# A change to a kernel

A Trainium2 kernel in raw Bass. Each change is traced through the code before it is run; then its result is given, and at the end why.

## The inputs

From the reference program:

~~~python
D_MODEL = 1024
BATCH = 1
SEQ = 1024
DEPTH = 2
DEC_BATCH = 8
DEC_SEQ = 4
PAST_LEN = 2048
PAGE_SIZE = 128
HEAD_DIM = 64
A_HEADS = 4
A_KV_HEADS = 2
IDX_HEADS = 4
IDX_DIM = 64
TOPK_MAX = 256
Q_BLOCK = 128
B_HEADS = 4
B_DK = 64
B_DV = 64
C_HEADS = 4
C_PATTERNS = ((128, 1), (512, 4), (2048, 16))
C_MAX_WINDOW = 2048
D_HEADS = 4
RET_DECAY_BASE = 5.0
ROPE_BASE = 10000.0
LIN_CHUNK = 64
N_BUCKETS = 32
MAX_DISTANCE = 2048
D_FF = -(-8 * D_MODEL // (3 * 256)) * 256
EPS = 1e-6
NEG_BIG = -1e30
F_FLOOR = 1e-30
D_IN = sum(w for _, w in IN_SPLITS)
MIX_WIDTH = (A_HEADS + C_HEADS + D_HEADS) * HEAD_DIM + B_HEADS * B_DV
kernel_name = 'hymba_style_dsa_hgrn2_dilated_retention_step'
F32 = jnp.float32
_drawn_inputs = setup_inputs
def setup_inputs(seed: int = 0) -> dict:
    key = jax.random.key(seed)
    ks = jax.random.split(key, 20)
    n_pages = PAST_LEN // PAGE_SIZE
    n_used = DEC_BATCH * n_pages
    n_pool = n_used + (n_used + 3) // 4
    c_buf = min(C_MAX_WINDOW, PAST_LEN)
    nrm = lambda k, shape, s: s * jax.random.normal(k, shape, F32)
    page_table = jax.random.permutation(ks[7], n_pool)[:n_used].reshape(DEC_BATCH, n_pages).astype(jnp.int32)
    return {
        'x_prompt': nrm(ks[0], (BATCH, SEQ, D_MODEL), 1.0),
        'x_sample': nrm(ks[1], (DEC_BATCH, DEC_SEQ, D_MODEL), 1.0),
        'cache_a_kv': nrm(ks[2], (DEPTH, n_pool, PAGE_SIZE, 2, A_KV_HEADS, HEAD_DIM), 1.0),
        'cache_a_kidx': nrm(ks[3], (DEPTH, n_pool, PAGE_SIZE, IDX_DIM), 1.0),
        'cache_c_kv': nrm(ks[4], (DEPTH, DEC_BATCH, c_buf, 2, C_HEADS, HEAD_DIM), 1.0),
        'state_hgrn': nrm(ks[5], (DEPTH, DEC_BATCH, B_HEADS, B_DK, B_DV), 1.0),
        'state_ret': nrm(ks[6], (DEPTH, DEC_BATCH, D_HEADS, HEAD_DIM, HEAD_DIM), 1.0),
        'page_table': page_table,
        'norm_mix': 1.0 + nrm(ks[8], (DEPTH, D_MODEL), 0.05),
        'w_in': nrm(ks[9], (DEPTH, D_MODEL, D_IN), D_MODEL ** -0.5),
        'hgrn_lb_logits': nrm(ks[10], (DEPTH, B_HEADS * B_DK), 1.0),
        'hgrn_norm': 1.0 + nrm(ks[11], (DEPTH, B_DV), 0.05),
        'rel_bias': nrm(ks[12], (N_BUCKETS, A_HEADS + C_HEADS), 0.1),
        'w_out': nrm(ks[13], (DEPTH, MIX_WIDTH, D_MODEL), MIX_WIDTH ** -0.5),
        'norm_ffn': 1.0 + nrm(ks[14], (DEPTH, D_MODEL), 0.05),
        'w_gate': nrm(ks[15], (DEPTH, D_MODEL, D_FF), D_MODEL ** -0.5),
        'w_up': nrm(ks[16], (DEPTH, D_MODEL, D_FF), D_MODEL ** -0.5),
        'w_down': nrm(ks[17], (DEPTH, D_FF, D_MODEL), D_FF ** -0.5),
        'norm_final': 1.0 + nrm(ks[18], (D_MODEL,), 0.05),
    }
def setup_inputs(seed=0):
    import zlib
    import numpy as np
    out = dict(_drawn_inputs(seed))
    spreads = {}
    factors = {'rel_bias': 4.374}
    for name, (base, spread) in spreads.items():
        noise = np.random.default_rng([zlib.crc32(name.encode()), seed]).standard_normal(out[name].shape)
        drawn = base * np.exp(spread * noise) if base else spread * noise
        out[name] = jnp.asarray(drawn.astype(out[name].dtype))
    for name, factor in factors.items():
        out[name] = (out[name] * factor).astype(out[name].dtype)
    return out
~~~

## The kernel

This version passes the check below. Parts that the changes do not touch are left out, as marked.

~~~python
from contextlib import ExitStack
import math
import numpy as np
import concourse.bass as bass
from concourse import mybir
F32 = mybir.dt.float32
F32R = mybir.dt.float32r
BF16 = mybir.dt.bfloat16
U32 = mybir.dt.uint32
I32 = mybir.dt.int32
ALU = mybir.AluOpType
ACT = mybir.ActivationFunctionType
AX = mybir.AxisListType.X
P = 128
D = 1024
DEPTH = 2
SEQ = 1024
NB, NT = 8, 4
NS = NB * NT
TT = SEQ + NS
KR = D // P
NCH, CW = 3, TT // 3
TILES = SEQ // P
PAST, PAGE, NPAGE, POOL = 2048, 128, 16, 160
E = 64
# ... lines 26 to 36 left out
NSLOT = 4
J_A, J_B, J_CV, J_C, J_D, J_OUT, J_GU = 0, 7, 15, 17, 21, 29, 37
PART = 6
# ... lines 40 to 46 left out
C_ONES, C_BD = _take(P), _take(P)
# ... lines 48 to 51 left out
C_EBD = _take(2 * 16)
# ... lines 53 to 61 left out
XO, MIX, AQ, AV, BI, CR, CV, SC, SS, QZA, WORK = (
    0, 8448, 16896, 20064, 21252, 23556, 27780, 30084, 35332, 34308, 37412)
SQ, ACC, VAR = (33664, 8448), (35776, 10560), (33664, 11616)
# ... lines 65 to 76 left out
QF, KG, TB, ATT_B, ATT_D = AQ, AQ + 2 * TT, WKEY, 12672, AQ
ZB, ZI = AQ, MIX + 6 * TT
XPART = [0, 3, 5, 7, KR]
TW = [0, 528, 264, 128, 64, 32, 16, 8]
KT = SC
ST, SIN, VB, KTS, ATS = KT + 2048, KT + 3072, KT + 4096, KT + 6144, KT + 6400
DILB, QZC, OSC = SC + 2816, [SC + 1280, SC + 1984], [AQ + 4 * CK, AQ + 4 * CK + 256]
# ... lines 84 to 89 left out
STAGE = [10496, 34308, 34308 + 9 * P]
STAGED = [0, 0, 1, 2, 1, 2, 1, 2]
# ... lines 92 to 99 left out
def build(nc, xT, wjobs, gains, consts, bits_u, ropet, decays, onehot, linemask, relb, lblog, ptab,
# ... lines 101 to 103 left out
    with ctx:
        def sb(name, shape, dt=F32, stack=ctx):
            return stack.enter_context(nc.sbuf_tensor(name, shape, dt))
        with ExitStack() as once:
            Hn = sb("Hn", [P, KR, TT], F32, once)
            WS = sb("WS", [P, NSLOT, SLOT], F32, once)
            U = sb("U", [P, WORK], F32, once)
        HnR = sb("HnR", [P, KR, TT], F32R)
        WSR = sb("WSR", [P, NSLOT, SLOT], F32R)
        sb("U_0", [P, HNH])
        HNHR = sb("HNHR", [P, KR, TT], F32R)
        HDHR = sb("HDHR", [P, PART * TT], F32R)
        HDLR = sb("HDLR", [P, PART * TT], F32R)
        WHR = sb("WHR", [P, NSLOT, 1024], F32R)
        sb("U_1", [P, WORK - SIL])
        X = U[:, XO:XO + KR * TT].rearrange("p (r t) -> p r t", t=TT)
# ... lines 120 to 129 left out
        PS = ctx.enter_context(nc.psum_tensor("PS", [P, 8, 512], F32))
        PSF = PS[:, :, :].rearrange("p b n -> p (b n)")
# ... lines 132 to 145 left out
        iq_in = {n: ctx.enter_context(nc.semaphore(f"iq_in{n}")) for n in range(4, NB)}
# ... lines 147 to 159 left out
        w_in = [ctx.enter_context(nc.semaphore(f"w_in{i}")) for i in range(NSLOT)]
        layer_sems = []
        def sem(name):
            s = ctx.enter_context(nc.semaphore(name))
            layer_sems.append(s)
            return s
        nrm_sq, nrm_acc, nrm_sum, nrm_inv, nrm_done = map(
            sem, ("nrm_sq", "nrm_acc", "nrm_sum", "nrm_inv", "nrm_done"))
        pj_ps, pj_ev = sem("pj_ps"), sem("pj_ev")
        pd_ps, pd_ev, pd_in, pd_rot, pd_val, pd_gate = (
            sem(f"pd_{q}") for q in ("ps", "ev", "in", "rot", "val", "gate"))
        pd_st = [sem(f"pd_st{i}") for i in range(3)]
        out_dma, x_out, x_in = sem("out_dma"), sem("x_out"), sem("x_in")
        sc_ps, sc_relu, sc_acc = sem("sc_ps"), sem("sc_relu"), sem("sc_acc")
        iqz0, iqz = sem("iqz0"), sem("iqz")
        ik_in = [sem(f"ik_in{i}") for i in range(4)]
        ss_ps, ss_relu, ss_wsel, ss_sum, ss_done = map(sem, ("ss_ps", "ss_relu", "ss_wsel", "ss_sum", "ss_done"))
        bi_in = [sem("bi_in0"), sem("bi_in1")]
        at_qk, at_add, at_exp, at_rc, at_tr, at_pt, at_pv, at_rb, at_mix = map(
            sem, ("at_qk", "at_add", "at_exp", "at_rc", "at_tr", "at_pt", "at_pv", "at_rb", "at_mix"))
        qz0, qz = sem("qz0"), sem("qz")
        kp_in = [sem("kp_in0"), sem("kp_in1"), sem("kp_in2")]
        vp_in = [sem("vp_in0"), sem("vp_in1"), sem("vp_in2")]
        cb_in = [sem(f"cb_in{i}") for i in range(4)]
# ... lines 184 to 189 stand in the diff
        g_qf, g_z, g_att, g_msk, g_msa, g_sat = map(
            sem, ("g_qf", "g_z", "g_att", "g_msk", "g_msa", "g_sat"))
        g_ready, g_tr, g_kn, g_kv, g_s, g_in, g_vb = map(
            sem, ("g_ready", "g_tr", "g_kn", "g_kv", "g_s", "g_in", "g_vb"))
        g_sin, g_skv, g_sst, g_o, g_sq, g_mean, g_cen, g_inv, g_gate, g_mix = map(
            sem, ("g_sin", "g_skv", "g_sst", "g_o", "g_sq", "g_mean", "g_cen", "g_inv", "g_gate", "g_mix"))
        gu_ps, gu_silu, gu_h = sem("gu_ps"), sem("gu_silu"), sem("gu_h")
        w_split, dn_ps, dn_add = sem("w_split"), sem("dn_ps"), sem("dn_add")
        sbias_in = sem("sbias_in")
        def cst(c, n):
            return CT[:, c:c + n]
        ident = cst(C_ID, P)
        def rows(base, n):
            return U[:, base:base + n * TT].rearrange("p (r t) -> p r t", t=TT)
        aq, iq, br, cr = rows(AQ, 3), rows(IQ, 3), rows(BR, 6), rows(CR, 4)
# ... lines 205 to 207 left out
        dr, zd, gate_d = Hn[:, 0:4, :], Hn[:, 4:8, :], Hn[:, 4:6, :]
        ndv = U[:, NDV:NDV + 2048].rearrange("p (i c) -> p i c", c=256)
        vown = (nbi[0:NS, 8, :], U[0:NS, DOWN:DOWN + 256])
        mixall = rows(MIX, KR)
        mixa, mixb, mixc, mixd = (mixall[:, 2 * m:2 * m + 2, :] for m in range(4))
# ... lines 213 to 228 left out
        LB, OML, EPSC = sm[:, 83:85], sm[:, 85:87], sm[:, 90:91]
# ... lines 230 to 233 left out
        NRM = ((nrm_sq, nrm_acc, nrm_sum, nrm_inv, 0), (nrm_sq, nrm_acc, nrm_sum, nrm_inv, 1),
               (first_sq, first_acc, first_sum, first_inv, 0))
        NRM_AT = (0, 1, 1)
        GFIN = GN[:, 2 * KR * DEPTH:2 * KR * DEPTH + KR]
        def slot(j, n):
# ... lines 239 to 247 stand in the diff
        proj = []
        for r in range(3):
            proj.append((J_A + r, "T", iq[:, r, :], 128))
# ... lines 251 to 284 left out
        UNITS = [(0, i) for i in range(TILES)] + [(1, i) for i in reversed(range(TILES))]
        GROUPS = [(u, hh, g) for u, (_, i) in enumerate(UNITS) for hh in range(2) for g in range((i + 4) // 4)]
        NU, NG = len(UNITS), len(GROUPS)
# ... lines 288 to 298 left out
        def att_units(k):
            at = (ATT_B, ATT_D)[k]
# ... lines 301 to 305 left out
        blk = [f0]
# ... lines 307 to 316 left out
        def pages(eng, L, pool_ap, dst, done, n, part=0):
# ... lines 318 to 320 left out
            for p in range(NPAGE):
                o = dst + p * PAGE
                eng.dma_start(U[part:part + pool_ap.shape[1], o:o + PAGE],
                              pool_ap[bass.ds(places[p] + L * POOL, 1)].rearrange("a p n -> (a p) n")
                              ).then_inc(done, 16)
        @block.gpsimd
        def _(pool):
# ... lines 328 to 331 left out
            with pool.Fori(0, DEPTH) as L:
                def load(j, n, used):
                    pool.wait_ge(*slot_used(used))
                    pool.dma_start(slot(j % NJOBS, n), wjobs[bass.ds(L * NJOBS + j, 1), :, 0:n].rearrange(
                        "a p n -> (a p) n")).then_inc(w_in[j % NJOBS % NSLOT], 16)
# ... lines 337 to 343 left out
                    pages(pool, L, v_pool, KB[n % 3], vq_in[n], n)
                def index_keys(n):
                    if n == 7:
# ... lines 347 to 353 stand in the diff
                    elif j == J_D + 4:
                        keys(3)
                        keys(5)
                    elif j == J_D + 5:
                        keys(7)
                    elif j == J_D + 6:
                        values(0)
                    elif j == J_D + 7:
                        values(3)
                        values(5)
                    elif j == J_OUT:
                        values(7)
                    load(j, job_floats(j), j - NSLOT)
                for i in range(NSLOT):
                    load(NJOBS + i, job_floats(i), max(j for j in range(NJOBS) if j % NSLOT == i))
# ... lines 369 to 375 left out
        def _(sp):
            sp.dma_start(PT[:, :], ptab).then_inc(ptab_in, 16)
            for i in range(4):
                part = slice(XPART[i], XPART[i + 1])
                sp.dma_start(X[:, part, :], xT[:, part, :]).then_inc(x_ld[i], 16)
            sp.wait_ge(ptab_in, 16)
            with sp.Fori(0, DEPTH) as L:
# ... lines 383 to 386 left out
                def store(dst, src):
                    sp.dma_start(dst, src).then_inc(out_dma, 16)
                    outs[0] += 1
                def bias_tiles(k, p):
                    for hh, h in enumerate(PAIRS[k][p]):
                        o = BIAS[k][p] + hh * SEQ
                        sp.dma_start(U[:, o:o + SEQ], btile[4 * k + h]).then_inc(bi_in[p], 16)
# ... lines 394 to 433 left out
                bias_tiles(0, 1)
                def cached(pool_ap, n, dst):
                    sp.dma_start(dst, pool_ap[bass.ds(L * NB + n, 1)].rearrange("a p n -> (a p) n")).then_inc(cb_in[n % 4], 16)
# ... lines 437 to 443 left out
                sp.wait_ge(as_k, NB + 4)
                for n in range(4, NB):
                    cached(ckT, n, held(n))
                sp.wait_ge(at_mix, NU)
                sp.dma_start(U[:, SIN:SIN + 1024], lay(sh)).then_inc(st_in, 16)
# ... lines 449 to 458 stand in the diff
                sp.dma_start(U[:, SIN_T:SIN_T + TT], ropet[:, TT:2 * TT]).then_inc(tab_in, 16)
# ... lines 460 to 466 stand in the diff
                for n in range(4, NB):
                    cached(cv, n, U[:, VC[n - 4]:VC[n - 4] + 2 * CK])
                sp.wait_ge(out_dma, 144)
                sp.wait_ge(at_mix, 2 * NU)
                sp.dma_start(U[:, SIN:SIN + 1024], lay(sr)).then_inc(st_in, 16)
                sp.dma_start(U[0:NS, DOWN:DOWN + 256].rearrange("p (r c) -> p r c", r=2), dval[0:NS, :, 8 * P:9 * P]
                             ).then_inc(pd_val, 16)
                sp.wait_ge(as_v, 2 * NB)
                sp.wait_ge(g_ready, 2)
                for r in range(2):
                    sp.dma_start(ndv[:, :, r * P:(r + 1) * P],
                                 dval[:, r, 0:8 * P].rearrange("p (i c) -> p i c", c=P)).then_inc(pd_val, 16)
                sp.wait_ge(as_mix, 2)
                sp.dma_start(X[:, 0:4, :], xres[:, 0:4, :]).then_inc(x_in, 16)
                sp.wait_ge(g_sat, 2)
                sp.dma_start(gate_d, dtok[:, 4:6, :]).then_inc(pd_gate, 16)
                sp.wait_ge(g_mix, 1)
                sp.dma_start(X[:, 4:8, :], xres[:, 4:8, :]).then_inc(x_in, 16)
                sp.wait_ge(g_sst, 2)
# ... lines 486 to 493 left out
            sp.dma_start(yT, Hn[:, :, :]).then_inc(out_dma, 16)
            sp.wait_ge(out_dma, 16)
        @block.tensor
        def _(pe):
# ... lines 498 to 503 left out
            def norm_sums(which):
                _, acc, done, _, base = NRM[which]
# ... lines 506 to 782 left out
            def gla(k, steps):
# ... lines 784 to 805 left out
                def products(r):
                    for c in range(TILES):
                        for a in range(2):
                            h = a + 2 * r
                            m = mm(PS[a * 64:a * 64 + 64, 5 - r, c * 64:(c + 1) * 64],
                                   klt[:, r, c, a * 64:a * 64 + 64], nbd[:, c, h * 64:(h + 1) * 64],
                                   start=True, stop=True, skip_group_check=True)
                    m.then_inc(g_kv, 1)
# ... lines 814 to 856 left out
                if k == 0:
                    pe.wait_ge(g_z, 14)
                pe.wait_ge(g_kn, 3 * k + 1)
# ... lines 860 to 864 left out
                pe.wait_ge(g_kn, 3 * k + 2)
# ... lines 866 to 868 left out
                m.then_inc(g_tr, 1)
# ... lines 870 to 876 left out
                for n in range(NB):
                    for h in range(H):
                        a, r = (h % 2) * 64, h // 2
                        so = SIN + n * P + r * 64
                        m = mm(PS[a:a + 64, 6, r * NS + n * NT:r * NS + (n + 1) * NT], U[a:a + 64, so:so + 64],
                               qe[a:a + 64, r, SEQ + n * NT:SEQ + (n + 1) * NT], start=False, stop=True,
                               skip_group_check=True)
                m.then_inc(g_sin, 1)
                pe.wait_ge(g_s, k + 1)
                for c in range(1, TILES):
# ... lines 887 to 890 left out
                m.then_inc(g_in, 1)
                pe.wait_ge(g_kn, 3 * k + 3)
                pe.wait_ge(g_vb, k + 1)
                for h in range(H):
                    a, r = (h % 2) * 64, h // 2
# ... lines 896 to 914 stand in the diff
                        pe.wait_ge(nrm_done, ready + k // 4 + 1)
                    mm(out, w(k)[0], x(k)[0], start=k == 0, stop=False)
                for k in range(n):
# ... lines 918 to 920 left out
                return i
            def halves(j):
                hi = WHR[:, j % NSLOT, :]
# ... lines 924 to 946 stand in the diff
                    for c in range(NCH):
                        t = 3 * r + c
                        if r == 0:
                            pe.wait_ge(dn_add, f * (3 * KR) + (3 * KR - 3 if c == 0 else 3 * KR))
                        pe.wait_ge(gu_h, f * (3 * PART) + t + 1)
                        def x(k):
                            return HNHR[:, k, c * CW:(c + 1) * CW], HnR[:, k, c * CW:(c + 1) * CW]
                        for b, j in enumerate((jg, ju)):
                            if c == 0:
                                pe.wait_ge(w_split, f * PJ + 2 * r + b + 1)
                            i = split_products(PS[:, 2 * (t % 3) + b, 0:CW], halves(j), x, KR,
                                               2 * NCH + 2 * c if r == 0 and b == 0 else None)
# ... lines 959 to 972 left out
            with pe.Fori(0, DEPTH) as L:
# ... lines 974 to 986 left out
                sample_a(L)
                pe.wait_ge(as_mix, 1)
                attend(0, qa, ka, lambda h, j: na[:, j, (h // 2) * 64:(h // 2) * 64 + 64])
# ... lines 990 to 996 stand in the diff
                def kc(h, o, w):
                    a = (h % 2) * 64
                    return cr[a:a + 64, 2 + h // 2, o:o + w]
                attend(1, qc, kc, lambda h, j: ncv[:, j, h * 64:(h + 1) * 64])
# ... lines 1001 to 1008 stand in the diff
                    ffn_part(f, PART)
                ffn_part(NPART, LASTR)
                norm_sums(1)
# ... lines 1012 to 1015 left out
        def _(act):
            def copy(out, in_):
                return act.activation(out, in_, ACT.Copy)
            def table(f, n):
                act.activation(sm[:, 152 + n:153 + n], EPSC, f)
# ... lines 1021 to 1025 left out
            def norm_squares(which, ready):
                sq, acc, _, _, base = NRM[which]
                at, tot = SQ[NRM_AT[which]], ACC[NRM_AT[which]]
                for m in range(KR):
                    if m < KR - 1:
# ... lines 1031 to 1034 left out
                        act.activation(U[:, o:o + TT], X[:, m, :], ACT.Square).then_inc(sq, 1)
                        continue
                    act.wait_ge(acc, 9 * base + m - 2)
                    for c in range(NCH):
                        ready(3 * m + c + 1)
                        o = at + (m % 2) * TT + c * CW
                        act.activation(U[:, o:o + CW], X[:, m, c * CW:(c + 1) * CW], ACT.Square).then_inc(sq, 1)
            def norm_inverse(which):
                _, _, done, inv, base = NRM[which]
                o = VAR[NRM_AT[which]]
                table(ACT.Ln, which)
                for c in range(NCH):
                    act.wait_ge(done, NCH * base + c + 1)
                    act.activation(U[:, o + c * CW:o + (c + 1) * CW], PS[:, (6 + c) % 8, 0:CW], ACT.Ln, bias=EPSC,
                                   scale=1.0 / D)
# ... lines 1050 to 1072 left out
            def project(nos):
                for n in nos:
# ... lines 1075 to 1077 left out
                    scale = E ** -0.5 if j in (J_A + 4, J_A + 5, J_C, J_C + 1) else 1.0
# ... lines 1079 to 1122 left out
            def spread_q(k):
                act.wait_ge(qz0, k + 1)
                for h in range(H):
                    if k == 0:
                        a, at, src = (h // 2) * 64, QZA, aq[:, h % 2, :]
                    else:
                        a, at, src = (h % 2) * 64, QZC[h // 2], cr[:, h // 2, :]
# ... lines 1130 to 1153 left out
            def retain(i, chunks=range(NCH)):
                at = STAGE[STAGED[i]]
# ... lines 1156 to 1174 left out
            def sample_a():
# ... lines 1176 to 1197 left out
                copy(U[:, SP:SP + 256], PS[:, 1, 0:256]).then_inc(as_os, 1)
# ... lines 1199 to 1204 left out
                i.then_inc(as_mix, 1)
                retain(7, (1, 2))
            def c_exp():
                act.wait_ge(as_max, 2)
                act.activation(HLOG, HLOG, ACT.Exp, bias=SMX, scale=-E ** -0.5, accum_out=SRS).then_inc(as_exp, 1)
            def c_turn():
                act.wait_ge(as_tr, 6)
                copy(U[:, CPT[0]:CPT[0] + 512], PS[:, 4, :]).then_inc(as_pt, 1)
# ... lines 1213 to 1215 left out
                copy(U[0:NS, CPT[7]:CPT[7] + P], PS[0:NS, 5, 384:512]).then_inc(as_pt, 1)
            def c_out(half):
                act.wait_ge(as_v, NB + 4 * half + 4)
                copy(U[:, OSC[half]:OSC[half] + 256], PS[:, (7, 4)[half], 0:256]).then_inc(as_os, 1)
            def c_mix():
                act.wait_ge(as_ot, 2)
                for h in range(H):
                    r, a = h // 2, (h % 2) * 64
                    o = r * P + NT * h
                    i = copy(tokens(mixc[:, r, :])[a:a + 64], pairs(PS[a:a + 64, 5, o:o + 1], 272))
                i.then_inc(as_mix, 1)
            def evict_b():
                att = att_units(0)
                for s in range(NB_DVE, len(STEPS_B)):
                    l, r, _ = STEPS_B[s]
                    w, n = 1 << (l - 1), 1 << (7 - l)
                    act.wait_ge(g_att, s + 1)
                    if s < NB_DVE + 2:
                        act.wait_ge(g_msk, s - 1)
                    prod = PSF[:, 1024 * (s % 3):1024 * (s % 3 + 1)].rearrange("p (g n w) -> p g n w", n=n, w=w)
                    dst = att[:, r].rearrange("p a c t -> p (a c) t")
                    for b in range(n):
# ... lines 1238 to 1259 stand in the diff
                act.activation(rows(ZB, 2), mixb, ACT.Square).then_inc(g_sq, 1)
                act.activation(br[:, 4:6, :], br[:, 4:6, :], ACT.Silu).then_inc(g_gate, 1)
                c_out(0)
                act.activation(sm[:, 159:160], EPSC, ACT.Exp)
                act.wait_ge(g_mean, 1)
                for c, b in enumerate((1, 3, 6)):
                    copy(z1[:, 0, c * CW:(c + 1) * CW], PS[:, b, 0:CW])
                copy(z1[:, 1, 0:2 * CW].rearrange("p (c w) -> p c w", w=CW), PS[:, 4:6, 0:CW])
                copy(z1[:, 1, 2 * CW:TT], PS[:, 7, 0:CW])
            def inverse_b():
                z1 = rows(ZI, 2)
                act.activation(z1, z1, ACT.Ln, bias=EPSC)
                act.drain()
# ... lines 1273 to 1289 stand in the diff
                    act.activation(U[:, SIL + (t % 3) * CW:SIL + (t % 3 + 1) * CW], PS[:, 2 * (t % 3), 0:CW],
                                   ACT.Silu).then_inc(gu_silu, 1)
            with act.Fori(0, DEPTH) as L:
# ... lines 1293 to 1303 left out
                act.activation(br[:, 0:2, :], br[:, 0:2, :], ACT.Silu).then_inc(g_act, 1)
# ... lines 1305 to 1307 left out
                act.wait_ge(pd_st[1], 64)
                attend(0)
                act.drain()
# ... lines 1311 to 1329 stand in the diff
                table(ACT.Silu, 5)
                with act.Fori(0, NPART) as f:
                    gates(f, PART)
# ... lines 1333 to 1340 left out
        def _(v):
            tt, ts, stt = v.tensor_tensor, v.tensor_scalar, v.scalar_tensor_tensor
            def gather(which, m):
                sq, acc, _, _, base = NRM[which]
                at, tot = SQ[NRM_AT[which]], ACC[NRM_AT[which]]
                if m < KR - 1:
                    v.wait_ge(sq, 10 * base + m + 1)
                    o = at + (m % 2) * TT
                    tt(out=U[:, tot:tot + TT], in0=U[:, tot:tot + TT], in1=U[:, o:o + TT], op=ALU.add).then_inc(acc, 1)
                    return
                v.drain()
                for c in range(NCH):
# ... lines 1353 to 1355 left out
                    tt(out=t, in0=t, in1=U[:, o:o + CW], op=ALU.add).then_inc(acc, 1)
# ... lines 1357 to 1361 left out
            tt(out=lbd, in0=LBL[:, :, :], in1=bc(lbm, 2, DEPTH), op=ALU.subtract).then_inc(lb_step, 1)
# ... lines 1363 to 1365 left out
            for q in range(5):
                v.wait_ge(line_ps, q + 1)
                tt(out=U[0:8, LSUM + q * 436:LSUM + (q + 1) * 436], in0=PS[0:8, 1 + q, 0:436],
                   in1=U[0:8, INIT + LINE + q * 436:INIT + LINE + (q + 1) * 436], op=ALU.add).then_inc(line_sb, 1)
# ... lines 1370 to 1389 left out
            def halve(hi, lo, x):
                v.tensor_copy(hi, x)
                v.drain()
                return tt(out=lo, in0=x, in1=hi.bitcast(F32), op=ALU.subtract)
# ... lines 1394 to 1557 left out
            def sample_a():
# ... lines 1559 to 1561 left out
                ts(SMX, SMX, -E ** -0.5, None, ALU.mult).then_inc(as_max, 1)
                v.wait_ge(as_exp, 1)
                norm_rows()
            def norm_rows():
                v.reciprocal(SRC, SRS)
                v.drain()
                ts(DG(0), ident, SRC, None, ALU.mult).then_inc(as_dg, 1)
            def c_max():
# ... lines 1570 to 1573 left out
                ts(SMX, SMX, E ** -0.5, None, ALU.mult).then_inc(as_max, 1)
            def split_out(L, m):
                j = J_OUT + m
                loaded(v, L, j)
                if m >= NSLOT:
                    v.wait_ge(wo_ps, 3 * (m - NSLOT + 1))
                halve(out_hi(m), WSR[:, j % NSLOT, 0:1024], slot(j, 1024)).then_inc(wo_split, 1)
            def split_mix(k):
                halve(mix_hi(k), HNHR[:, k, :], mixall[:, k, :]).then_inc(mx_split, 1)
            def add_out(L):
                v.wait_ge(x_in, 32)
                for m in range(KR):
                    if 2 <= m < 6:
                        split_out(L, m + 2)
                    for c in range(NCH):
# ... lines 1589 to 1595 stand in the diff
                    if m == KR - 2:
                        v.wait_ge(out_dma, 176)
# ... lines 1598 to 1617 stand in the diff
                        prod = PS[:, 5 - r, c * 64:(c + 1) * 64]
                        if c == 0:
                            i = v.tensor_copy(sts[:, c, r, :], prod)
                        else:
                            i = stt(out=sts[:, c, r, :], in0=sts[:, c - 1, r, :], scalar=ebp[r][c], in1=prod,
                                    op0=ALU.mult, op1=ALU.add)
# ... lines 1624 to 1639 stand in the diff
                    ts(f0[:, r, :], f0[:, r, :], OML[:, r:r + 1], LB[:, r:r + 1], ALU.mult, ALU.add)
                v.drain()
                ts(f0, f0, F_FLOOR, None, ALU.max)
            def gla_b():
# ... lines 1644 to 1648 left out
                def diagonal(s, r, half):
                    v.wait_ge(g_att, s + 1)
                    tt(out=att[:, r, :, 4 * half:4 * half + 4, :],
                       in0=PSF[:, 1024 * (s % 3):1024 * (s % 3 + 1)].rearrange("p (a c t) -> p a c t", a=2, c=4),
                       in1=bc(bc(cst(C_ID, P), 1, 4), 1, 2), op=ALU.mult).then_inc(g_msk, 1)
# ... lines 1654 to 1660 left out
                def update(l, r):
                    w, n = 1 << (l - 1), TT if l < 3 else SEQ
                    qs, ks = (x[:, r, 0:n].rearrange("p (n s w) -> p n s w", s=2, w=w) for x in (qf, kg))
                    b = blk[l - 1][:, r, 0:n // w]
                    tt(out=qs[:, :, 1, :], in0=qs[:, :, 1, :], in1=bc(b[:, 0::2], 2, w), op=ALU.mult)
                    tt(out=ks[:, :, 0, :], in0=ks[:, :, 0, :], in1=bc(b[:, 1::2], 2, w), op=ALU.mult
                       ).then_inc(g_z, 1)
# ... lines 1668 to 1704 left out
            def gate_b():
                v.wait_ge(g_sq, 1)
                v.wait_ge(g_gate, 1)
                stt(out=mixb, in0=mixb, scalar=HG, in1=br[:, 4:6, :], op0=ALU.mult, op1=ALU.mult).then_inc(g_gated, 1)
            def finish_b():
                v.wait_ge(g_inv, 1)
                tt(out=mixb, in0=mixb, in1=rows(ZI, 2), op=ALU.mult).then_inc(g_mix, 1)
                v.drain()
# ... lines 1713 to 1723 left out
            def decay_d():
                v.drain()
                for dst, zr, c0, c1 in ((kld, 2, C_KD, C_KDS), (qed, 0, C_QD, C_QDS)):
                    for r in range(2):
                        for lo, w, n, c in ((0, P, TILES, c0), (SEQ, NT, NB, c1)):
                            i = tt(out=dst[:, r, lo:lo + n * w].rearrange("p (c w) -> p c w", w=w),
                                   in0=zd[:, zr + r, lo:lo + n * w].rearrange("p (c w) -> p c w", w=w),
                                   in1=bc(CT[:, c + r * w:c + (r + 1) * w], 1, n), op=ALU.mult)
                    i.then_inc(g_dec, 1)
            def gla_d():
# ... lines 1734 to 1736 left out
                for s, (_, r, half) in enumerate(STEPS_D):
                    v.wait_ge(g_att, len(STEPS_B) + s + 1)
                    tt(out=att[:, r, :, 4 * half:4 * half + 4, :],
                       in0=PSF[:, 1024 * (s % 3):1024 * (s % 3 + 1)].rearrange("p (a c t) -> p a c t", a=2, c=4),
                       in1=bc(dec[:, r], 2, 4), op=ALU.mult).then_inc(g_msk, 1)
                for a in range(2):
                    i = tt(out=ats[:, a::2, :], in0=PS[0:NS, 6 + a, 0:2 * NS].rearrange("p (r t) -> p r t", r=2),
                           in1=U[0:NS, DEC + H * P:DEC + DECAYS].rearrange("p (h t) -> p h t", h=H)[:, a::2, :],
                           op=ALU.mult)
# ... lines 1746 to 1769 stand in the diff
                halve(WHR[:, j % NSLOT, 0:n], WSR[:, j % NSLOT, 0:n], slot(j, n)
                      ).then_inc(w_split, 1)
            def ffn_part(L, f, n):
                for r in range(n):
# ... lines 1774 to 1776 left out
                    for c in range(NCH):
                        t = 3 * r + c
                        v.wait_ge(gu_silu, f * (3 * PART) + t + 1)
                        hi = HDHR[:, t * CW:(t + 1) * CW]
                        lo = HDLR[:, t * CW:(t + 1) * CW]
                        x = U[:, HT + (t % 3) * CW:HT + (t % 3 + 1) * CW]
                        tt(out=x, in0=PS[:, 2 * (t % 3) + 1, 0:CW], in1=U[:, SIL + (t % 3) * CW:SIL + (t % 3 + 1) * CW],
                           op=ALU.mult)
                        v.drain()
                        halve(hi, lo, x).then_inc(gu_h, 1)
                for i in (2, 3):
                    split_weights(L, f, 2 * n + i, n * P)
                for m in range(KR):
                    for c in range(NCH):
                        v.wait_ge(dn_ps, f * (3 * KR) + 3 * m + c + 1)
                        xx = X[:, m, c * CW:(c + 1) * CW]
                        tt(out=xx, in0=PS[:, 3 * (m % 2) + c, 0:CW], in1=xx, op=ALU.add).then_inc(dn_add, 1)
# ... lines 1794 to 1803 left out
            with v.Fori(0, DEPTH) as L:
# ... lines 1805 to 1813 left out
                ts(OML, LB, -1.0, 1.0, ALU.mult, ALU.add)
                score()
                select()
# ... lines 1817 to 1833 stand in the diff
                v.drain().then_inc(dn_add, 3 * KR)
                norm_apply(0, GFFN, True, lambda c: (nrm_inv, c + 1))
                for i in (2, 3):
# ... lines 1837 to 1851 left out
def _constants():
# ... lines 1853 to 1864 left out
    ts, tt = tok[:, None], tok[None]
# ... lines 1866 to 1883 left out
    rows = 8 * ((ht // NT == head[None]) & (ht % NT == p[None] % NT))
# ... lines 1885 to 1921 left out
def _layout(inp):
# ... lines 1923 to 1926 left out
    for j0, cols in _columns().items():
        for q, c in enumerate(cols):
            part = w_in[:, :, :, c].transpose(0, 2, 1, 3)
# ... lines 1930 to 1956 left out
    st = lambda a: a.reshape(DEPTH, NB, 2, P, E).transpose(0, 3, 1, 2, 4).reshape(DEPTH, P, 1024)
# ... lines 1958 to 1989 left out
    sp = lambda a: a.reshape(DEPTH, 2, E, 2, E).transpose(0, 3, 1, 2, 4).reshape(DEPTH, 1, H, E, E)
# ... lines 1991 to 1995 left out
~~~

## The check

Each version is built for the chip and then run in the instruction-level simulator with its race detector on. The run must end, and the outputs must be finite and agree with the reference within bounds. A version can fail by a data race, a semaphore race, a deadlock, NaN or inf, wrong values, a read of memory that it has not written, or a refusal by the build. The simulator fills memory that was never written with NaN and refuses most reads of bytes that still belong to an earlier tile. The race detector takes semaphore waits and drains, with what follows from them, as order. Queue order serves between TensorE's matmuls and transposes, except in the row-tile case below; on another engine it does not order a compute instruction's write after an earlier compute instruction's read, whatever the distance. It also counts as data races, when nothing orders them, two engines on one PSUM bank and 32-partition quadrant, reads included; two matmuls from different row tiles of one tiling mode into one bank and quadrant; and two Pool instructions in which different Q7 cores both read or both write the same 16 partitions, the cores being counted from each operand's start partition. A wait on an engine's compute instruction covers its earlier compute instructions. Most reads of SBUF or PSUM bytes last written under another tensor's name are refused, padding included.

## Change 1, to the kernel above

~~~diff
--- before.py
+++ after.py
@@ -184,6 +184,7 @@
         as_l1 = sem("as_l1")
         as_k, as_qk, as_max, as_exp, as_dg, as_tr, as_pt, as_v, as_os, as_ot, as_mix = map(
             sem, ("as_k", "as_qk", "as_max", "as_exp", "as_dg", "as_tr", "as_pt", "as_v", "as_os", "as_ot", "as_mix"))
+        mp_split = sem("mp_split")
         wo_ps, wo_add, wo_split, mx_split = map(sem, ("wo_ps", "wo_add", "wo_split", "mx_split"))
         tab_in, dec_in, st_in = sem("tab_in"), sem("dec_in"), sem("st_in")
         g_act, g_dec, g_gated = sem("g_act"), sem("g_dec"), sem("g_gated")
@@ -239,9 +240,18 @@
             return WS[:, j % NSLOT, 0:n]
         def out_hi(m):
             s = m % NSLOT
-            return HDHR[:, 4 * TT + s * 1024:4 * TT + (s + 1) * 1024] if s < 2 else HDLR[:, (s - 2) * 1024:(s - 1) * 1024]
+            if s < 2:
+                return HnR[:, 6:8, :].rearrange("p r t -> p (r t)")[:, s * 1024:(s + 1) * 1024]
+            return HDHR[:, 4 * TT + (s - 2) * 1024:4 * TT + (s - 1) * 1024]
         def mix_hi(k):
-            return HDLR[:, 2048 + k * TT:2048 + (k + 1) * TT] if k < 4 else HDHR[:, (k - 4) * TT:(k - 3) * TT]
+            return HDLR[:, 2048 + k * TT:2048 + (k + 1) * TT] if k < 4 else \
+                HDLR[:, 2048 - TT:2048] if k == 4 else HDHR[:, (k - 5) * TT:(k - 4) * TT]
+        MEAN_AT, VAR_AT = (6, 0, 2), (4, 6, 0)
+        UNIT_AT = (2, 3, 4, 5, 6, 7, 0, 1)
+        def pair(at):
+            return PS[:, at:at + 2, 0:CW]
+        def part(c):
+            return slice(c * CW, (c + 1) * CW)
         SLOT_SUM = [16 * ((NJOBS - 1 - i) // NSLOT + 1) for i in range(NSLOT)]
         def loaded(eng, L, j, more=0):
             eng.wait_ge(w_in[j % NSLOT], L * SLOT_SUM[j % NSLOT] + 16 * (j // NSLOT + 1) + more * 16)
@@ -347,7 +357,17 @@
                         pool.wait_ge(nrm_done, 6)
                         pool.wait_ge(x_out, 16)
                     pages(pool, L, ikT, IKB[n % NIK], iq_in[n], n, 64)
+                def split_mix(k):
+                    hi = mix_hi(k)
+                    pool.tensor_copy(hi, mixall[:, k, :])
+                    pool.drain()
+                    pool.tensor_tensor(out=HNHR[:, k, :], in0=mixall[:, k, :], in1=hi.bitcast(F32), op=ALU.subtract
+                                       ).then_inc(mp_split, 1)
                 for j in range(NSLOT, NJOBS):
+                    if j == J_OUT + NSLOT:
+                        pool.wait_ge(at_mix, 2 * NU)
+                        for k in range(2):
+                            split_mix(k)
                     if j == NSLOT:
                         for n in range(4, NB):
                             index_keys(n)
@@ -449,10 +469,14 @@
                 sp.wait_ge(as_k, 2 * NB)
                 for n in range(4):
                     cached(cv, n, held(n))
+                sp.wait_ge(g_att, 4)
+                sp.wait_ge(g_qf, 1)
+                bias_tiles(1, 0)
+                sp.wait_ge(g_z, 2)
+                bias_tiles(1, 1)
                 sp.wait_ge(g_sst, 1)
                 store(lay(hgP), U[:, ST + 7 * P:ST + 8 * P])
                 store(lay(hgS), U[:, SIN:SIN + 1024])
-                bias_tiles(1, 0)
                 sp.wait_ge(as_v, NB + 4)
                 sp.dma_start(dr, dtok[:, 0:4, :]).then_inc(pd_in, 16)
                 sp.dma_start(U[:, COS:COS + TT], ropet[:, 0:TT]).then_inc(tab_in, 16)
@@ -460,7 +484,6 @@
                 for o in range(0, P, 64):
                     for a, z in ((0, 32), (32, 0)):
                         sp.dma_start(zd[o + z:o + z + 32], dtok[o + a:o + a + 32, 0:4, :]).then_inc(pd_rot, 16)
-                bias_tiles(1, 1)
                 sp.dma_start(U[:, DEC:DEC + DECAYS], decays).then_inc(dec_in, 16)
                 sp.wait_ge(g_gated, 1)
                 sp.wait_ge(g_mean, 1)
@@ -896,19 +919,29 @@
                     m = mm(PS[a:a + 64, 4 + r, :], U[0:NS, KTS + r * P + a:KTS + r * P + a + 64],
                            U[0:NS, VB + h * 512:VB + (h + 1) * 512], start=True, stop=True, skip_group_check=True)
                 m.then_inc(g_skv, 1)
-            def head_mean(k, src, ready, done, times, banks=((0, 1, 2), (3, 4, 5))):
-                pe.wait_ge(*ready)
-                if k == 1:
-                    pe.wait_ge(g_sst, 2)
+            def head_mean_b():
+                at = ((1, 3, 6), (4, 5, 7))
+                pe.wait_ge(g_sq, 1)
                 for r in range(2):
-                    if k == 0 and r == 1:
+                    if r == 1:
                         pe.wait_ge(g_sst, 1)
                     for c in range(NCH):
-                        if banks[r][c] == 7:
+                        if at[r][c] == 7:
                             pe.wait_ge(as_os, 2)
-                        m = mm(PS[:, banks[r][c], 0:CW], cst(C_BD, P), src[:, r, c * CW:(c + 1) * CW],
-                               start=True, stop=True)
-                m.then_inc(done, 1)
+                        m = mm(PS[:, at[r][c], 0:CW], cst(C_BD, P), rows(ZB, 2)[:, r, part(c)], start=True, stop=True)
+                m.then_inc(g_mean, 1)
+            def head_norm_d():
+                for c in range(NCH):
+                    pe.wait_ge(g_o, 2 if c == 0 else 3)
+                    for r in range(2):
+                        m = mm(PS[:, MEAN_AT[c] + r, 0:CW], cst(C_BD, P), mixd[:, r, part(c)], start=True, stop=True)
+                    m.then_inc(g_mean, 1)
+                pe.wait_ge(g_sst, 2)
+                for c in range(NCH):
+                    pe.wait_ge(g_sq, 2 + c)
+                    for r in range(2):
+                        m = mm(PS[:, VAR_AT[c] + r, 0:CW], cst(C_BD, P), Hn[:, r, part(c)], start=True, stop=True)
+                    m.then_inc(g_mean, 1)
             def split_products(out, w, x, n, ready=None):
                 for k in range(n):
                     if ready is not None and k % 4 == 0:
@@ -924,23 +957,35 @@
                 lo = WSR[:, j % NSLOT, 0:1024]
                 return lambda k: (hi[:, k * P:(k + 1) * P], lo[:, k * P:(k + 1) * P])
             def project_out(L):
-                pe.wait_ge(g_inv, 2)
-                for m in range(KR):
-                    pe.wait_ge(wo_split, m + 1)
+                def products(u, ks):
+                    m, c = u // NCH, u % NCH
                     hi, lo = out_hi(m), WSR[:, (J_OUT + m) % NSLOT, 0:1024]
-                    for c in range(NCH):
-                        u = 3 * m + c
-                        if u >= 6:
-                            pe.wait_ge(wo_add, u - 5)
-                        t = slice(c * CW, (c + 1) * CW)
-                        for k in range(KR):
-                            if u == 0:
-                                pe.wait_ge(mx_split, k + 1)
-                            w = slice(k * P, (k + 1) * P)
-                            mm(PS[:, u % 6, 0:CW], hi[:, w], mix_hi(k)[:, t], start=k == 0, stop=False)
-                            mm(PS[:, u % 6, 0:CW], hi[:, w], HNHR[:, k, t], start=False, stop=False)
-                            i = mm(PS[:, u % 6, 0:CW], lo[:, w], mix_hi(k)[:, t], start=False, stop=k == KR - 1)
-                        i.then_inc(wo_ps, 1)
+                    out = PS[:, UNIT_AT[u % 8], 0:CW]
+                    for k in ks:
+                        if u == 0 and k < 2:
+                            pe.wait_ge(mp_split, k + 1)
+                        elif u == 0 and k < 6:
+                            pe.wait_ge(mx_split, k - 1)
+                        w = slice(k * P, (k + 1) * P)
+                        mm(out, hi[:, w], mix_hi(k)[:, part(c)], start=k == 0, stop=False)
+                        mm(out, hi[:, w], HNHR[:, k, part(c)], start=False, stop=False)
+                        i = mm(out, lo[:, w], mix_hi(k)[:, part(c)], start=False, stop=k == KR - 1)
+                    return i
+                pe.wait_ge(g_cen, 3)
+                pe.wait_ge(wo_split, 1)
+                for u in range(2):
+                    products(u, range(6))
+                for c in range(NCH):
+                    if c == 2:
+                        pe.wait_ge(g_inv, 2)
+                        products(c, range(6))
+                    pe.wait_ge(mx_split, 5 + c)
+                    products(c, range(6, KR)).then_inc(wo_ps, 1)
+                for u in range(NCH, NCH * KR):
+                    pe.wait_ge(wo_split, u // NCH + 1)
+                    if u >= 8:
+                        pe.wait_ge(wo_add, u - 7)
+                    products(u, range(KR)).then_inc(wo_ps, 1)
             def ffn_part(f, n):
                 for r in range(n):
                     jg, ju = J_GU + 2 * r, J_GU + 2 * r + 1
@@ -990,7 +1035,7 @@
                 pe.wait_ge(at_mix, NU)
                 gla(0, STEPS_B)
                 c_values(range(4), 7)
-                head_mean(0, rows(ZB, 2), (g_sq, 1), g_mean, 1, ((1, 3, 6), (4, 5, 7)))
+                head_mean_b()
                 def qc(h, o, w):
                     a = (h % 2) * 64
                     return cr[a:a + 64, h // 2, o:o + w]
@@ -1001,8 +1046,7 @@
                 pe.wait_ge(at_mix, 2 * NU)
                 c_values(range(4, NB), 4)
                 gla(1, STEPS_D)
-                head_mean(1, mixd, (g_o, 2), g_mean, 2)
-                head_mean(1, Hn[:, 0:2, :], (g_sq, 2), g_mean, 3)
+                head_norm_d()
                 project_out(L)
                 norm_sums(0)
                 with pe.Fori(0, NPART) as f:
@@ -1238,22 +1282,36 @@
                         p = 2 * w * b
                         i = copy(dst[p:p + w, :, p + w:p + 2 * w], prod[p:p + w, :, b, :])
                     i.then_inc(g_msa, 1)
-            def states(k):
+            def states_b():
                 for r in range(2):
-                    act.wait_ge(g_tr, 3 * k + r + 1)
+                    act.wait_ge(g_tr, r + 1)
                     copy(U[:, KT + r * 1024:KT + (r + 1) * 1024], PSF[:, 3072:4096]).then_inc(g_kn, 1)
-                act.wait_ge(g_tr, 3 * k + 3)
+                act.wait_ge(g_tr, 3)
                 copy(U[0:NS, KTS:KTS + 256], PS[0:NS, 7, 0:256]).then_inc(g_kn, 1)
-                mix = (mixb, mixd)[k]
-                act.wait_ge(g_sin, k + 1)
-                if k == 1:
-                    act.wait_ge(g_mix, 1)
+                act.wait_ge(g_sin, 1)
                 for r in range(2):
-                    copy(mix[:, r, SEQ:TT], PS[:, 6, r * NS:(r + 1) * NS])
-                act.wait_ge(g_in, k + 1)
+                    copy(mixb[:, r, SEQ:TT], PS[:, 6, r * NS:(r + 1) * NS])
+                act.wait_ge(g_in, 1)
                 for r in range(2):
-                    i = copy(mix[:, r, 0:SEQ], PSF[:, 1024 * r:1024 * (r + 1)])
+                    i = copy(mixb[:, r, 0:SEQ], PSF[:, 1024 * r:1024 * (r + 1)])
                 i.then_inc(g_o, 1)
+            def states_d():
+                for r in range(2):
+                    act.wait_ge(g_tr, r + 4)
+                    copy(U[:, KT + r * 1024:KT + (r + 1) * 1024], PSF[:, 3072:4096]).then_inc(g_kn, 1)
+                inverse_b()
+                act.wait_ge(g_tr, 6)
+                copy(U[0:NS, KTS:KTS + 256], PS[0:NS, 7, 0:256]).then_inc(g_kn, 1)
+                act.wait_ge(pd_gate, 16)
+                act.activation(gate_d, gate_d, ACT.Silu).then_inc(g_gate, 1)
+                table(ACT.Ln, 4)
+                act.wait_ge(g_mix, 1)
+                act.wait_ge(g_sin, 2)
+                for r in range(2):
+                    copy(mixd[:, r, SEQ:TT], PS[:, 6, r * NS:(r + 1) * NS])
+                act.wait_ge(g_in, 2)
+                for half in range(2):
+                    copy(mixd[:, :, half * 512:(half + 1) * 512], PS[:, half:half + 3:2, :]).then_inc(g_o, 1)
             def norm_b():
                 z1 = rows(ZI, 2)
                 act.drain()
@@ -1273,17 +1331,15 @@
                 act.activation(z1, z1, ACT.Exp, scale=-0.5).then_inc(g_inv, 1)
             def finish_d():
                 z0, z1 = Hn[:, 0:2, :], Hn[:, 2:4, :]
-                act.wait_ge(g_cen, 1)
-                act.activation(z0, mixd, ACT.Square).then_inc(g_sq, 1)
-                act.wait_ge(pd_gate, 16)
-                act.activation(gate_d, gate_d, ACT.Silu).then_inc(g_gate, 1)
-                table(ACT.Ln, 4)
-                act.wait_ge(g_mean, 3)
-                for r in range(2):
-                    act.activation(z1[:, r, :].rearrange("p (c w) -> p c w", w=CW), PS[:, 3 * r:3 * r + 3, 0:CW],
-                                   ACT.Ln, bias=EPSC)
+                for c in range(NCH):
+                    act.wait_ge(g_cen, c + 1)
+                    act.activation(z0[:, :, part(c)], mixd[:, :, part(c)], ACT.Square).then_inc(g_sq, 1)
+                for c in range(NCH):
+                    act.wait_ge(g_mean, 5 + c)
+                    act.activation(z1[:, :, part(c)], pair(VAR_AT[c]), ACT.Ln, bias=EPSC)
                 act.drain()
-                act.activation(z1, z1, ACT.Exp, scale=-0.5).then_inc(g_inv, 1)
+                for c in range(NCH):
+                    act.activation(z1[:, :, part(c)], z1[:, :, part(c)], ACT.Exp, scale=-0.5).then_inc(g_inv, 1)
             def gates(f, n):
                 for t in range(3 * n):
                     act.wait_ge(gu_ps, f * (3 * PART) + t + 1)
@@ -1311,19 +1367,17 @@
                 c_exp()
                 c_turn()
                 evict_b()
-                states(0)
+                states_b()
                 norm_b()
                 attend(1)
                 c_out(1)
                 c_mix()
-                act.drain()
-                inverse_b()
                 act.wait_ge(out_dma, 144)
                 act.drain()
                 act.wait_ge(g_ready, 2)
-                states(1)
+                states_d()
                 finish_d()
-                act.wait_ge(g_mix, 2)
+                act.wait_ge(mx_split, 8)
                 act.wait_ge(out_dma, 176)
                 norm_squares(0, lambda n: act.wait_ge(wo_add, n))
                 norm_inverse(0)
@@ -1589,7 +1643,7 @@
                         u = 3 * m + c
                         v.wait_ge(wo_ps, u + 1)
                         xx = X[:, m, c * CW:(c + 1) * CW]
-                        tt(out=xx, in0=PS[:, u % 6, 0:CW], in1=xx, op=ALU.add).then_inc(wo_add, 1)
+                        tt(out=xx, in0=PS[:, UNIT_AT[u % 8], 0:CW], in1=xx, op=ALU.add).then_inc(wo_add, 1)
                     if m >= 2:
                         v.drain()
                         gather(0, m - 1)
@@ -1598,20 +1652,13 @@
                         split_weights(L, 0, 0, 1024)
                 gather(0, KR - 1)
                 split_weights(L, 0, 1, 1024)
-            def states(k):
-                if k == 0:
-                    ebp = [[blk[7][:, r, c:c + 1] for c in range(TILES)] for r in range(2)]
-                    ebs = [blk[2][:, r, 256:264] for r in range(2)]
-                else:
-                    eb = cst(C_EBD, 32).rearrange("p (r c) -> p r c", r=2)
-                    ebp = [[eb[:, r, c:c + 1] for c in range(TILES)] for r in range(2)]
-                    ebs = [eb[:, r, 8:16] for r in range(2)]
-                    v.wait_ge(pd_val, 48)
+            def own_values(k):
                 for h in range(H):
                     i = tt(out=U[0:NS, VB + h * 512:VB + (h + 1) * 512].rearrange("p (n e) -> p n e", n=NB),
                            in0=bc(vown[k][:, h * 64:(h + 1) * 64], 1, NB),
                            in1=bc(CT[0:NS, C_NM:C_NM + NB], 2, 64), op=ALU.mult)
                 i.then_inc(g_vb, 1)
+            def chain(k, ebp):
                 v.wait_ge(g_kv, 2 * k + 2)
                 for c in range(TILES):
                     for r in range(2):
@@ -1624,16 +1671,36 @@
                     if c == TILES - 1:
                         i.then_inc(g_s, 1)
                     v.drain()
+            st = U[:, SIN:SIN + 1024].rearrange("p (n r e) -> p n r e", n=NB, r=2)
+            def decay_old(k, ebs):
                 v.wait_ge(g_sin, k + 1)
-                st = U[:, SIN:SIN + 1024].rearrange("p (n r e) -> p n r e", n=NB, r=2)
                 for r in range(2):
                     tt(out=st[:, :, r, :], in0=st[:, :, r, :], in1=bc(ebs[r], 2, 64), op=ALU.mult)
                 v.drain()
+            def add_new(k):
                 v.wait_ge(g_skv, k + 1)
                 for r in range(2):
                     i = tt(out=st[:, :, r, :], in0=PS[:, 4 + r, :].rearrange("p (n e) -> p n e", n=NB),
                            in1=st[:, :, r, :], op=ALU.add)
                 i.then_inc(g_sst, 1)
+            def states_b():
+                own_values(0)
+                chain(0, [[blk[7][:, r, c:c + 1] for c in range(TILES)] for r in range(2)])
+                decay_old(0, [blk[2][:, r, 256:264] for r in range(2)])
+                add_new(0)
+            def states_d(L):
+                eb = cst(C_EBD, 32).rearrange("p (r c) -> p r c", r=2)
+                v.wait_ge(pd_val, 48)
+                own_values(1)
+                split_out(L, 0)
+                chain(1, [[eb[:, r, c:c + 1] for c in range(TILES)] for r in range(2)])
+                decay_old(1, [eb[:, r, 8:16] for r in range(2)])
+                finish_b()
+                for k in range(2, 4):
+                    split_mix(k)
+                add_new(1)
+                v.wait_ge(as_mix, 2)
+                split_mix(4)
             def decay_b():
                 v.wait_ge(g_act, 2)
                 for r in range(2):
@@ -1746,24 +1813,24 @@
                 i.then_inc(g_sat, 1)
             def finish_d(L):
                 z1 = Hn[:, 2:4, :]
+                for c in range(NCH):
+                    v.wait_ge(g_mean, 2 + c)
+                    stt(out=mixd[:, :, part(c)], in0=pair(MEAN_AT[c]), scalar=-1.0, in1=mixd[:, :, part(c)],
+                        op0=ALU.mult, op1=ALU.add).then_inc(g_cen, 1)
                 v.wait_ge(g_in, 2)
-                for k in range(4, 6):
-                    split_mix(k)
-                v.wait_ge(g_mean, 2)
-                for r in range(2):
-                    m3 = mixd[:, r, :].rearrange("p (c w) -> p c w", w=CW)
-                    i = stt(out=m3, in0=PS[:, 3 * r:3 * r + 3, 0:CW], scalar=-1.0, in1=m3, op0=ALU.mult, op1=ALU.add)
-                i.then_inc(g_cen, 1)
-                for m in range(4):
+                split_mix(5)
+                v.wait_ge(g_sq, 4)
+                v.wait_ge(g_gate, 2)
+                tt(out=mixd, in0=mixd, in1=gate_d, op=ALU.mult)
+                split_out(L, 1)
+                for c in range(NCH):
+                    v.wait_ge(g_inv, 2 + c)
+                    tt(out=mixd[:, :, part(c)], in0=mixd[:, :, part(c)], in1=z1[:, :, part(c)], op=ALU.mult)
+                    v.drain()
+                    hi = HDHR[:, TT:3 * TT].rearrange("p (r t) -> p r t", t=TT)[:, :, part(c)]
+                    halve(hi, HNHR[:, 6:8, part(c)], mixd[:, :, part(c)]).then_inc(mx_split, 1)
+                for m in range(2, 4):
                     split_out(L, m)
-                v.wait_ge(g_inv, 2)
-                tt(out=mixd, in0=mixd, in1=z1, op=ALU.mult)
-                v.drain()
-                v.wait_ge(g_gate, 2)
-                tt(out=mixd, in0=mixd, in1=gate_d, op=ALU.mult).then_inc(g_mix, 1)
-                v.drain()
-                for k in range(6, 8):
-                    split_mix(k)
             def split_weights(L, f, i, n):
                 j = J_GU + i
                 loaded(v, L, j, f * (PJ // NSLOT))
@@ -1817,17 +1884,12 @@
                 decay_b()
                 attend(0)
                 gla_b()
-                states(0)
+                states_b()
                 gate_b()
                 attend(1)
                 decay_d()
                 gla_d()
-                for k in range(2):
-                    split_mix(k)
-                finish_b()
-                for k in range(2, 4):
-                    split_mix(k)
-                states(1)
+                states_d(L)
                 finish_d(L)
                 add_out(L)
                 v.drain().then_inc(gu_h, 3)
~~~

### Trace

1. Hunks in order.
   - New layer semaphore `mp_split`.
   - `out_hi` moves slots 0 and 1 to `HnR[:, 6:8]` and slots 2 and 3 to HDHR. `mix_hi` moves rows 4 to 7. New bank tables `MEAN_AT`, `VAR_AT`, `UNIT_AT`.
   - Pool gains `split_mix` for rows 0 and 1, placed before load J_OUT+4.
   - SP issues both `bias_tiles(1, ·)` earlier, behind `g_att`, `g_qf` and `g_z`.
   - PE: `head_mean` is split into `head_mean_b` and a chunked `head_norm_d`; `project_out` uses eight banks.
   - ACT: `states` is split; `inverse_b` moves; `finish_d` is chunked; its closing wait on `g_mix` becomes `act.wait_ge(mx_split, 8)`.
   - DVE: `add_out` reads by `UNIT_AT`; `states` is split into parts; `finish_d` is chunked; the split order changes.

2. Do the new areas fit and stay apart? TT = 1056, and HDHR and HDLR hold 6336 floats each. `out_hi(0)` and `out_hi(1)` use 2048 of the 2112 floats of `HnR[:, 6:8]`. `out_hi(2)` and `out_hi(3)` use HDHR 4224..6272. `mix_hi(0..3)` use HDLR 2048..6272, row 4 uses HDLR 992..2048, and rows 5..7 use HDHR 0..3168. No two overlap, and all are inside their tensors.

3. `HnR[:, 6:8]` has the bytes of `zd` rows 2 and 3. `decay_d` reads those on DVE, and `split_out` writes them later, from `split_out(L, 0)` on. In between, `gla_d` waits on `g_att` for the D steps. PE's wait on `g_msk` in the D steps stands in unprinted lines; given it, the reads are finished. `gate_d` is `Hn[:, 4:6]`, which is separate.

4. Pool's split: `pool.wait_ge(at_mix, 2 * NU)` comes before reads of `mixall[:, 0]` and `mixall[:, 1]`. PE waits `as_mix` 1 before `attend(0)`, so the sample columns of `mixa` are covered through `at_mix`. The copy and the subtract are divided by `pool.drain()`. All operands are in SBUF and start at partition 0, so each Q7 core keeps its own partitions; the Trainium skill's GPSIMD page gives core k partitions 16k to 16k+15. The tensor constants suggest HNH = 8448 (HNHR over MIX, SIL at 33664 matching `SQ`). Then `mix_hi(0)` and `mix_hi(1)` are U 25280..27392, inside CR (23556..27780), which `attend(1)` reads until `at_mix` 2·NU. The load of job J_OUT+4 needed its slot's earlier use anyway, so the added Pool wait closes no cycle there.

5. `bias_tiles(1, ·)` moved: the values of `BIAS[1]` are left out, so whether `g_att` 4, `g_qf` 1 and `g_z` 2 free those bytes cannot be judged. The waits cannot block, since PE and DVE produce those counts after `at_mix` NU without needing a later SP step in the printed lines.

6. PSUM of `head_norm_d`.
   - ACT copies `PS[:, half:half+3:2, :]`, banks {0,2} then {1,3}, each raising `g_o` to 2 and 3.
   - Mean 0 uses banks 6 and 7 after `g_o` 2; ACT's reads of 6 and 7 precede that increment. It covers tokens 0..351, inside the first 512.
   - Means 1 and 2 use banks 0,1 and 2,3 after `g_o` 3.
   - Variance 0 uses 4,5 after `g_sst` 2. Variance 1 reuses 6,7 after `g_sq` 3, which implies `g_cen` 2. Variance 2 reuses 0,1 after `g_sq` 4.
   - Units 0 and 1 take banks 2 and 3 after `g_cen` 3. Unit 2 takes bank 4 after `g_inv` 2, when every Ln has drained. Unit 8 returns to bank 2 behind `wo_add` 1.

   Bank use holds.

7. `states_d` on ACT: `inverse_b` writes ZI, which is MIX + 6·TT, the bytes of `mixd`. The copies into `mixd` follow `act.wait_ge(g_mix, 1)`, raised by `finish_b` after its read of ZI. `pd_gate` is loaded by SP after `as_mix` 2 and `g_sat` 2, both raised earlier by ACT's `c_mix` and DVE's `gla_d`. No cycle appears.

8. DVE's `split_mix(4)` at HDLR 992 follows `add_new(1)`, whose wait on `g_skv` 2 covers every earlier PE matmul of `gla(1)`. It also follows `as_mix` 2. `split_mix(5)`, over ATT_D's bytes, follows `g_in` 2. These close.

9. The count of `mx_split`, per layer.
   - `states_d`: `for k in range(2, 4): split_mix(k)` gives 1 and 2; `split_mix(4)` gives 3.
   - `finish_d`: `split_mix(5)` gives 4; the loop over c does `halve(...).then_inc(mx_split, 1)` three times, giving 5, 6 and 7.
   - Rows 0 and 1 raise `mp_split`, on Pool, not `mx_split`.

   The old code made eight DVE calls, k = 0..7, which matched PE's old `mx_split, k + 1`. The new PE waits are k − 1 for k = 2..5 (1 to 4) and 5 + c (5 to 7). The total is 7.

10. Who asks for more? ACT, after `finish_d()`: `act.wait_ge(mx_split, 8)`. Could an eighth increment come later from DVE? After `finish_d(L)` comes `add_out`, whose splits raise `wo_split` and `w_split`. `halve` itself raises nothing, and the trailing drains raise `gu_h` and `dn_add`. The semaphore is made by `sem`, so it belongs to the layer's set, and no printed line adds to it elsewhere. The old total of eight, which matched PE's old waits, makes a hidden increment unlikely.

11. Following it through: ACT stops there and never reaches `norm_squares(0, ...)`, so `nrm_sq` stays low. DVE's `gather(0, m - 1)` in `add_out` waits `sq` at m = 2 and stops. PE then lacks `wo_add` and stops. SP and Pool wait on the layer's end.

12. Weighing: the stall happens in the first layer on every schedule. The moved bias loads are only a possible race, resting on unseen addresses, while the other new accesses are closed by the lines quoted. The forecast is a hang on ACT's wait for `mx_split` to reach 8, when only 7 increments exist.

Verdict before the run: it deadlocks (chance of passing: 3 in 100).

### Result

The version deadlocked.

~~~text
DeadlockException: Deadlock detected!
simulate(): machine quiescent with 6 timeline(s) still parked — deadlock:
  Core 0: DVE waits for ACT, ACT waits for DVE.
  The program has branches, so an instruction said to be still to come may never run.
  Core 0: DVE is stuck at I-16311 (TensorTensor, kernel.py:1403): nrm_sq (Sem136) is 0 and must be >= 2. ACT I-14493 (Activation, kernel.py:1079) would add 1, but comes 1 instruction after I-14492, where ACT is stuck; 19 more instructions would add to it.
  Core 0: ACT is stuck at I-14492 (EventSemaphore, just before kernel.py:1079): mx_split (Sem208) is 7 and must be >= 8. DVE I-16225 (TensorTensor, kernel.py:1447) adds 1 on each pass of its loop, and DVE is stuck in that loop at I-16311; 6 more instructions would add to it.
  Core 0: SP is stuck at I-7371 (EventSemaphore, just before kernel.py:514): layer_done (Sem117) is 0 and must be >= 4. PL I-3821 (Drain, just after kernel.py:345) would add 1, but comes 159 instructions after I-17468, where PL is stuck; 3 more instructions would add to it.
  Core 0: PE is stuck at I-11201 (EventSemaphore, just before kernel.py:970): wo_split (Sem207) is 5 and must be >= 6. DVE I-16190 (TensorTensor, kernel.py:1447) adds 1 on each pass of its loop, and DVE is stuck in that loop at I-16311; 7 more instructions would add to it.
  Core 0: PL is stuck at I-17468 (FusedRegOps, just before kernel.py:345): wo_ps (Sem205) is 15 and must be >= 18. PE I-10859 (Matmult, kernel.py:972) adds 1 on each pass of its loop, and PE is stuck in that loop at I-11201; 23 more instructions would add to it.
~~~

## Trying a fix

Steps 9 and 10 found it: the message's `mx_split` "is 7 and must be >= 8" is ACT's wait, and `nrm_sq` at 0 is DVE's behind it. The wait must ask for 7, the last chunk of `finish_d`; Pool's rows count on `mp_split`.

~~~diff
--- before.py
+++ after.py
@@ -1378,5 +1378,5 @@
                 states_d()
                 finish_d()
-                act.wait_ge(mx_split, 8)
+                act.wait_ge(mx_split, 7)
                 act.wait_ge(out_dma, 176)
                 norm_squares(0, lambda n: act.wait_ge(wo_add, n))
~~~

DVE raises `mx_split` seven times per layer, so ACT passes after the last `halve` of `finish_d`, which follows `add_new(1)` and every read of `mixd`. PE's highest wait is also 7. What the stall hid is the risk: the norm sums after units in banks 6, 7 and 0, and the second layer with the early bias loads. DVE's adds precede its last `nrm_acc` increments, so the banks are likely ordered, and the first layer ran far without a race report. Chance of passing: 86 in 100.

The patched version passed the check.

The run confirms that ACT's count of eight was the only fault this check finds, and that nothing the stall hid fails it; it does not test any hunk alone, and the patched version was not run on a chip. The patch cures the fault: no part of the change is undone, and no printed line shows another place to mend. The forecast's bank order rested on left-out lines of `norm_sums`.

## Why change 1 failed

The deciding rule is the code's arithmetic: a wait for at least a count can pass only if the program's increments add up to that count. The Trainium skill's page on debugging hangs lists unsatisfiable semaphore waits among the causes of a hang, so a chip would hang too (not run).

Before the change, ACT's closing wait was on `g_mix`, which DVE raised in `finish_b` and again in `finish_d`, and the eight `split_mix` calls matched PE's waits.

The trace in hindsight. The forecast was right, by the real cause. Steps 9 and 10 decided it.

Step 11 is partly false. "PE then lacks `wo_add` and stops": after the adds of m = 2, `wo_add` is 9, and u = 15 needs only 8; PE stops on `wo_split`, 5 of 6, because DVE never reaches `split_out(L, 5)` at m = 3. "SP and Pool wait on the layer's end": Pool waits for `wo_ps` 18, at 15; only SP waits for `layer_done`.

Step 3 rested on an unprinted `g_msk` wait, step 4 on a guessed HNH, and step 5 left the `BIAS[1]` addresses open. The patched version keeps the moved bias loads and passes, so step 5's doubt is settled under this check.

To carry over. When a change moves part of a loop's increments to another semaphore or regroups rows into chunks, recount the total and compare it with every wait on that semaphore, on every engine, including a wait the change newly adds.
